# A change to a kernel

A Trainium2 kernel in raw Bass. Each change is traced through the code before it is run; then its result is given, and at the end why.

## The inputs

From the reference program:

~~~python
D_MODEL = 1024
BATCH = 1
SEQ = 1024
DEPTH = 1
N_ATT_HEADS = 8
ATT_HEAD_DIM = 128
KV_LORA = 256
IDX_HEADS = 8
IDX_DIM = 64
TOPK_MAX = 256
Q_BLOCK = 128
N_RET_HEADS = 4
RET_QK_DIM = 128
RET_V_DIM = 256
RET_CHUNK = 128
N_GROUPS = 4
EXPERTS_PER_GROUP = 4
N_EXPERTS = N_GROUPS * EXPERTS_PER_GROUP
EXPERT_FF = 256
TOP_K_EXPERTS = 2
EPS = 1e-6
ATT_Q_W = N_ATT_HEADS * ATT_HEAD_DIM
RET_QK_W = N_RET_HEADS * RET_QK_DIM
RET_V_W = N_RET_HEADS * RET_V_DIM
SPLITS = (ATT_Q_W, KV_LORA, IDX_HEADS * IDX_DIM, IDX_DIM, IDX_HEADS,
          RET_QK_W, RET_QK_W, RET_V_W, RET_V_W, D_MODEL, D_MODEL)
IN_WIDTH = sum(SPLITS)
kernel_name = "hybrid_dsa_retention_hmoe_block"
_drawn_inputs = setup_inputs
def setup_inputs(seed: int = 0) -> dict:
    key = jax.random.key(seed)
    ks = jax.random.split(key, 24)
    L = DEPTH
    f32 = jnp.float32
    def nrm(k, shape, fan_in):
        return jax.random.normal(k, shape, f32) * (fan_in ** -0.5)
    def gain(k, shape):
        return 1.0 + 0.02 * jax.random.normal(k, shape, f32)
    return {
        "x": jax.random.normal(ks[0], (BATCH, SEQ, D_MODEL), f32),
        "norm1_g": gain(ks[1], (L, D_MODEL)),
        "w_in": nrm(ks[2], (L, D_MODEL, IN_WIDTH), D_MODEL),
        "kv_norm_g": gain(ks[3], (L, KV_LORA)),
        "w_kv_up": nrm(ks[4], (L, KV_LORA, 2 * ATT_HEAD_DIM), KV_LORA),
        "q_norm_g": gain(ks[5], (L, ATT_HEAD_DIM)),
        "k_norm_g": gain(ks[6], (L, ATT_HEAD_DIM)),
        "idx_k_norm_g": gain(ks[7], (L, IDX_DIM)),
        "ret_norm_g": gain(ks[8], (L, N_RET_HEADS, RET_V_DIM)),
        "w_att_branch": nrm(ks[9], (L, ATT_Q_W, D_MODEL), ATT_Q_W),
        "w_ret_branch": nrm(ks[10], (L, RET_V_W, D_MODEL), RET_V_W),
        "w_out": nrm(ks[11], (L, D_MODEL, D_MODEL), D_MODEL),
        "norm2_g": gain(ks[12], (L, D_MODEL)),
        "w_group_router": nrm(ks[13], (L, D_MODEL, N_GROUPS), D_MODEL),
        "b_group_router": 0.01 * jax.random.normal(ks[14], (L, N_GROUPS), f32),
        "w_expert_router": nrm(ks[15], (L, D_MODEL, N_EXPERTS), D_MODEL),
        "b_expert_router": 0.01 * jax.random.normal(ks[16], (L, N_EXPERTS), f32),
        "w_exp_gate": nrm(ks[17], (L, N_EXPERTS, D_MODEL, EXPERT_FF), D_MODEL),
        "w_exp_up": nrm(ks[18], (L, N_EXPERTS, D_MODEL, EXPERT_FF), D_MODEL),
        "w_exp_down": nrm(ks[19], (L, N_EXPERTS, EXPERT_FF, D_MODEL), EXPERT_FF),
    }
def setup_inputs(seed=0):
    import zlib
    import numpy as np
    out = dict(_drawn_inputs(seed))
    spreads = {}
    factors = {'kv_norm_g': 4.135,
     'q_norm_g': 4.737,
     'k_norm_g': 7.95,
     'ret_norm_g': 21.436,
     'b_group_router': 15.638,
     'b_expert_router': 45.068,
     'norm2_g': 6.763}
    for name, (base, spread) in spreads.items():
        noise = np.random.default_rng([zlib.crc32(name.encode()), seed]).standard_normal(out[name].shape)
        drawn = base * np.exp(spread * noise) if base else spread * noise
        out[name] = __import__('jax').numpy.asarray(drawn.astype(out[name].dtype))
    for name, factor in factors.items():
        out[name] = (out[name] * factor).astype(out[name].dtype)
    return out
~~~

## The kernel

This version passes the check below. Parts that the changes do not touch are left out, as marked.

~~~python
from contextlib import ExitStack
import numpy as np
import concourse.bass as bass
from concourse import mybir
ALU = mybir.AluOpType
ACT = mybir.ActivationFunctionType
F32 = mybir.dt.float32
F32R = mybir.dt.float32r
I32 = mybir.dt.int32
U32 = mybir.dt.uint32
X = mybir.AxisListType.X
P = 128
S = 1024
D = 1024
NT = S // P
KT = D // P
HA, DH = 8, 128
# ... lines 18 to 20 left out
HR, DK, DV = 4, 128, 256
NG, EPG, NE, FF = 4, 4, 16, 256
# ... lines 23 to 25 left out
BANK = 512
# ... lines 27 to 37 left out
K_ID = 0
K_REL = K_ID + P
# ... lines 40 to 49 left out
NTILE = S * 2 // P + NE - 1
NX = 4
K_SI = K_TI + 32
K_TOK = K_SI + HA
K_IO = K_TOK + 2 * NT
K_END = K_IO + P
NGAIN = 21
GAMMA = [1.0 - 2.0 ** (-5.0 - h) for h in range(HR)]
GC = [g ** P for g in GAMMA]
def constants():
    c = np.zeros((P, K_END), np.float64)
    p = np.arange(P)[:, None]
    i = np.arange(P)[None, :]
    c[:, K_ID:K_ID + P] = p == i
    c[:, K_REL:K_REL + S] = np.arange(S)[None, :] - p
    c[:, K_CAUS:K_CAUS + P] = np.where(i <= p, 0.0, -BIG)
    for h, g in enumerate(GAMMA):
        c[:, K_RM + h * P:K_RM + (h + 1) * P] = np.where(p <= i, g ** -(p + 1.0), 0.0) * DK ** -0.5
        c[:, K_QD + h] = g ** (np.arange(P) + 1.0)
        c[:, K_KD + h] = g ** (P - 1.0 - np.arange(P)) * DK ** -0.5
    c[:, K_TRI:K_TRI + P] = p < i
    c[:, K_THR:K_THR + NE * NT] = np.tile(np.arange(NT) * float(P), NE)[None, :]
    e = np.arange(NE)
    c[:, K_EXC:K_EXC + NE * NE] = (e[None, :] < e[:, None]).astype(np.float64).reshape(1, -1)
    c[:, K_P16:K_P16 + NE] = NE - e
# ... lines 75 to 81 stand in the diff
    def __init__(self, full, free):
        self.full, self.free = full, free
        self.count = [0] * 8
        self.released = [None] * 8
        self.at = {}
    def use(self, name, bank, n=1):
        before = sorted({self.released[b] for b in range(bank, bank + n)} - {None})
        self.count[bank] += 1
        for b in range(bank, bank + n):
            self.released[b] = (bank, self.count[bank])
        self.at[name] = (bank, self.count[bank], before)
    def col(self, name):
        return self.at[name][0] * BANK
    def wait_free(self, eng, name):
        for b, n in self.at[name][2]:
            eng.wait_ge(self.free[b], n)
    def wait_full(self, eng, name):
        eng.wait_ge(self.full[self.at[name][0]], self.at[name][1])
    def wait_read(self, eng, name):
        eng.wait_ge(self.free[self.at[name][0]], self.at[name][1])
    def filled(self, inst, name):
        inst.then_inc(self.full[self.at[name][0]], 1)
    def read(self, inst, name):
        inst.then_inc(self.free[self.at[name][0]], 1)
class Seq:
    def __init__(self, eng, sem):
        self.eng, self.sem, self.n = eng, sem, 0
    def mark(self, inst):
        self.n += 1
        inst.then_inc(self.sem, 1)
    def wait(self):
        self.eng.wait_ge(self.sem, self.n)
# ... lines 114 to 116 left out
class Step:
    def __init__(self, n):
        self.n, self.half, self.parity = n, n // 2, n % 2
    def __add__(self, d):
        return Step(self.n + d)
    def __sub__(self, d):
        return Step(self.n - d)
    def reached(self, n):
        return self.n >= n
def each_step(work, last):
    for i in range(last + 1):
        work(Step(i))
def program(nc, w, scratch, out):
    ctx = ExitStack()
    with ctx:
        def sem(name):
            return ctx.enter_context(nc.semaphore(name))
        base = (nc.sbuf_base + 63) // 64 * 64
        place = [base]
        def sb(name, shape, dt=F32, at=None):
            n = 4 * int(np.prod(shape[1:]))
            off = place[0] if at is None else at
            if at is None:
                place[0] += (n + 31) // 32 * 32
            assert off + n <= nc.sbuf_usable_end, (name, off + n, nc.sbuf_usable_end)
            return nc.alloc_sbuf_tensor_at(name, shape, dt, offset=off)
        cst = sb("cst", [P, K_END])
        gains = sb("gains", [P, 64])
        small = sb("small", [P, 512])
        slot = sb("slot", [P, 2, NT], U32)
# ... lines 147 to 152 stand in the diff
        NR, NH = 4, 4
        wr_at = place[0]
        w_raw = [sb(f"w_raw{i}", [P, BANK]) for i in range(NR)]
        w_hi = [sb(f"w_hi{i}", [P, BANK], F32R) for i in range(NH)]
# ... lines 157 to 161 left out
        kT_hi = sb("kT_hi", [P, S], F32R)
# ... lines 163 to 165 left out
        r1 = place[0]
        ps = ctx.enter_context(nc.psum_tensor("ps", [P, 8 * BANK], F32))
        def r1t(name, shape, off, dt=F32):
            return sb(name, shape, dt, at=r1 + 4 * off)
# ... lines 170 to 199 left out
        qT_lo = [[sb(f"qT_lo{2 * i + g}", [P, 4, P], F32R, at=at) for g, at in enumerate(pair)] for i, pair in enumerate(
            [(wr_at + 4 * BANK * (NR - 1), wr_at + 4 * BANK * (NR + NH - 1)),
             (wr_at + 4 * BANK * (NR + 2 * NH - 1), r1 + 4 * 18432)])]
        prob = [r1t(f"prob{i}", [P, S], 4096 + i * S) for i in range(4)]
        pT = r1t("pT", [P, NT, 2, 4 * P], 8192)
        aT = [r1t(f"aT{i}", [P, HA, P], 16384 + i * D) for i in range(2)]
        sig = [r1t(f"sig{i}", [P, 4, S], i * 4096) for i in range(4)]
        a_raw = [sb(f"a_raw{i}", [P, S], at=v_at + i * 4096) for i in range(2)]
        a_hi = [sb(f"a_hi{i}", [P, S], F32R, at=dist_at + i * 4096) for i in range(2)]
        a_lo = [sb(f"a_lo{i}", [P, S], F32R, at=dist_at + 8192 + i * 4096) for i in range(2)]
        h_sb = r1t("h_sb", [P, NT, D], 0)
# ... lines 211 to 214 left out
        lgT = r1t("lgT", [NG + NE, S], 17760)
        lgt = r1t("lgt", [P, NT, NG + NE], 17592)
        n2T = sb("n2T", [P, NT, D], at=nt_at)
        n2sq = sb("n2sq", [P, D], at=dist_at + 4 * 2048)
        rs = sb("rs", [P, 16, NT * NE], at=dist_at)
# ... lines 220 to 225 stand in the diff
        e_x = [sb(f"e_x{i}", [P, D], at=nt_at + 8 * W3 + i * 4 * D if i < 2 else wr_at + 16 * W3 + 16 * D + 16 * FF + (i - 2) * 4 * D)
               for i in range(NX)]
        e_y = [sb(f"e_y{i}", [P, D], at=nt_at + 8 * W3 + 8 * D + i * 4 * D) for i in range(2)]
        e_hi = [sb(f"e_hi{i}", [P, W3], F32R, at=wr_at + i * 4 * W3) for i in range(2)]
        e_lo = [sb(f"e_lo{i}", [P, W3], F32R, at=wr_at + (2 + i) * 4 * W3) for i in range(2)]
        e_at = wr_at + 16 * W3
        x_hi = [sb(f"x_hi{i}", [P, KT, P], F32R, at=e_at + i * 4 * D) for i in range(2)]
        x_lo = [sb(f"x_lo{i}", [P, KT, P], F32R, at=e_at + (2 + i) * 4 * D) for i in range(2)]
        gated = sb("gated", [P, FF], at=e_at + 16 * D)
# ... lines 235 to 248 stand in the diff
        free = [sem(f"bank_free{b}") for b in range(8)]
        w_in = [sem(f"w_in{i}") for i in range(NR)]
        hi_ready, lo_ready, chunk_used = sem("hi_ready"), sem("lo_ready"), sem("chunk_used")
        s_dve, s_act, s_pool = sem("dve_seq"), sem("act_seq"), sem("pool_seq")
        sq_done, rstd1, xn_done, nhi_done = sem("sq_done"), sem("rstd1"), sem("xn_done"), sem("nhi_done")
        kv_sq, kv_rstd, ckv_n, k_sq, k_rstd, k_n = (sem(n) for n in ("kv_sq", "kv_rstd", "ckv_n", "k_sq", "k_rstd", "k_n"))
        gains_done, relu_used, dist_done = sem("gains_done"), sem("relu_used"), sem("dist_done")
        qi_hi_done, ki_hi_done = sem("qi_hi_done"), sem("ki_hi_done")
        kT_hi_done, qT_hi_done = sem("kT_hi_done"), sem("qT_hi_done")
        q0_stored, q0_squares, q1_stored, q_squares = sem("q0_stored"), sem("q0_squares"), sem("q1_stored"), sem("q_squares")
        sT_done, state_done, ret_stored = sem("sT_done"), sem("state_done"), sem("ret_stored")
        o_mu, o_var, o_rstd, o_done = sem("o_mu"), sem("o_var"), sem("o_rstd"), sem("o_done")
        q_in, q_scaled = [sem(f"q_in{i}") for i in range(2)], sem("q_scaled")
        mx_done, ex_done, p_done = sem("mx_done"), sem("ex_done"), sem("p_done")
        att_stored = [sem(f"att_stored{i}") for i in range(2)]
        a_in = [sem(f"a_in{i}") for i in range(2)]
        a_hi_ready, a_lo_ready = sem("a_hi_ready"), sem("a_lo_ready")
        mixed, mix_hi, mix_lo = sem("mixed"), sem("mix_hi"), sem("mix_lo")
        xres_in, h_stored = [sem(f"xres_in{t}") for t in range(NT)], sem("h_stored")
        rt_in, h_half_sq, h_sq, h_rstd, n2_done, n2_stored = (sem(n) for n in ("rt_in", "h_half_sq", "h_sq", "h_rstd", "n2_done", "n2_stored"))
        g_shift, g_exp, e_shift, e_exp = (sem(n) for n in ("g_shift", "g_exp", "e_shift", "e_exp"))
        chosen, ranked, owner_done = sem("chosen"), sem("ranked"), sem("owner_done")
        hot_done, token_done = sem("hot_done"), sem("token_done")
        ew_in = [[sem(f"ew_in{i}{j}") for j in range(3)] for i in range(2)]
        ex_in = [sem(f"ex_in{i}") for i in range(NX)]
        ehi_done, elo_done = [sem(f"ehi_done{j}") for j in range(3)], [sem(f"elo_done{j}") for j in range(3)]
        exT_full, exT_hi, exT_lo = sem("exT_full"), sem("exT_hi"), sem("exT_lo")
# ... lines 276 to 283 stand in the diff
        blocks = [
            ("kv", "R", [cols(wi, C_KV, KVL, 0), cols(wi, C_KI, DI + HI, KVL)]),
            ("qi", "C", [cols(wi, C_QI, BANK)]),
        ]
# ... lines 288 to 301 left out
        number = {name: i for i, (name, _, _) in enumerate(blocks)}
# ... lines 303 to 308 left out
        bk = Banks(full, free)
# ... lines 310 to 312 left out
        for half in range(2):
# ... lines 314 to 320 left out
        for half in range(2):
# ... lines 322 to 327 left out
        for half in range(2):
# ... lines 329 to 357 left out
        for g in range(2):
            bk.use(("qT", 0, g), 6 + g)
        for m in range(STEPS + 6):
            if m < STEPS:
                bk.use(("lg", m), 2 * (m % 2), 2)
            if 2 <= m < STEPS + 2:
                for i in range((m - 2) // HA // 4 + 1):
                    bk.use(("pT", m - 2, i), 4 + i)
            if pv_at(m) and pv_at(m)[2] == 0:
                bk.use(("pv", *pv_at(m)[:2]), 6)
            if q_turned_at(m):
                bk.use(("qT", *q_turned_at(m)), 7)
        for name in [b[0] for b in blocks[10:]]:
            use_block(name)
        for t in range(NT):
            bk.use(("n2T", t), 2 * (t % 2), 2)
        for g in range(2):
            bk.use(("rt", g), 4 + g)
# ... lines 376 to 381 stand in the diff
            return ps[:, c:c + n]
        def used(c):
            i, k = chunks[c]
            if k == KT - 1:
# ... lines 386 to 388 left out
        def tile_at(i):
            return i.half + i.parity * ((NTILE + 1) // 2)
# ... lines 391 to 394 left out
        def _(sp):
# ... lines 396 to 402 left out
            for t in range(NT):
                sp.dma_start(xin[:, t, :], w["x"][t * P:(t + 1) * P, :]).then_inc(x_in[t], 16)
                if t == 3:
                    sp.dma_start(cst[:], w["cst"]).then_inc(const_in, 16)
# ... lines 407 to 412 left out
            def load_q(t):
                if t >= 2:
                    bk.wait_full(sp, ("qT", t - 2, 1))
                    sp.dma_start(qrow[t % 2][:].rearrange("p h d -> p (h d)"),
                                 q_dram[t * P:(t + 1) * P, :]).then_inc(q_in[t % 2], 16)
                    return
                bk.wait_full(sp, ("ro", HR - 2 + t, 3))
                sp.dma_start(qrow[t][:, 0:4].rearrange("p h d -> p (h d)"),
                             q_dram[t * P:(t + 1) * P, 0:BANK]).then_inc(q_in[t], 16)
# ... lines 422 to 437 left out
            for n, (name, k) in enumerate(act_chunks):
# ... lines 439 to 441 left out
                src = att_dram if name[:2] == "ba" else ret_dram
# ... lines 443 to 450 left out
                        sp.dma_start(xres[:, t, :], w["x"][t * P:(t + 1) * P, :]).then_inc(xres_in[t], 16)
            sp.dma_start(g2b[:], w["norm2_g"].partition_broadcast(P)).then_inc(rt_in, 16)
            sp.dma_start(w_rt[:], w["w_rt"].rearrange("(k p) n -> p k n", p=P)).then_inc(rt_in, 16)
# ... lines 454 to 460 stand in the diff
            def load_expert(i):
                n = tile_at(i)
                e = sp.value_load(owner[0:1, n:n + 1], min_val=0, max_val=NE - 1)
                b = i.parity
                new = {"cond": sp.value_load(fresh[0:1, n:n + 1], min_val=0, max_val=1)} if i.reached(2) else {}
                for j in range(2):
                    if i.reached(2):
                        sp.wait_ge(elo_done[j], i.n - 1)
                    for at, src in ((0, w["w_gate"]), (FF, w["w_up"])):
                        rows = src[bass.ds(e * D, D), :].rearrange("(p k) f -> p (k f)", p=P)[:, j * 1024:(j + 1) * 1024]
                        sp.dma_start(e_raw[b][:, j * 2048 + at * 4:j * 2048 + at * 4 + 1024], rows, **new).then_inc(ew_in[b][j], 16)
                    if not i.reached(2) and i.n == 1 and j == 0:
                        sp.wait_ge(ex_in[0], 16)
                if i.reached(2):
                    sp.wait_ge(elo_done[2], i.n - 1)
# ... lines 476 to 492 stand in the diff
            def three(out, a, b, first, last, skip=False):
                mm(out, a[0], b[0], start=first, stop=False, skip_group_check=skip)
                mm(out, a[0], b[1], start=False, stop=False, skip_group_check=skip)
                return mm(out, a[1], b[0], start=False, stop=last, skip_group_check=skip)
            def gemm(name):
                i = number[name]
                kind = blocks[i][1]
                width = sum(p[2] for p in blocks[i][2])
                for k in range(KT):
# ... lines 502 to 505 left out
                    if kind == "A":
# ... lines 507 to 649 left out
            for m in range(STEPS + 6):
# ... lines 651 to 674 left out
                if pv_at(m):
                    t, g, part = pv_at(m)
# ... lines 677 to 700 left out
            for t in range(NT):
                pe.wait_ge(n2_done, t + 1)
                bk.wait_free(pe, ("n2T", t))
                for k in range(KT):
                    last = tr(ps[:, bk.col(("n2T", t)) + k * P:bk.col(("n2T", t)) + (k + 1) * P], xres[:, t, k * P:(k + 1) * P], ident)
                bk.filled(last, ("n2T", t))
# ... lines 707 to 714 left out
            bk.filled(last, ("lgt",))
# ... lines 716 to 718 left out
            mm(bank(name, (NT + 1) * NE), ones[:], o_pre[:], start=True, stop=False, skip_group_check=True)
            bk.filled(mm(bank(name, NT * NE), cst[:, K_TRI:K_TRI + P], rs[:, 7, :], start=False, stop=True, skip_group_check=True), name)
            pe.wait_ge(hot_done, 1)
            name = ("token",)
            bk.wait_free(pe, name)
            for n in range(2 * NT):
# ... lines 725 to 730 stand in the diff
                    pe.wait_ge(exT_lo, i.n)
                for k in range(KT):
                    last = tr(ps[:, B_XT + k * P:B_XT + (k + 1) * P], e_x[i.n % NX][:].rearrange("s (p k) -> s k p", k=KT)[:, k, :], ident)
                last.then_inc(exT_full, 1)
            def gate_up(i):
                b = i.parity
                pe.wait_ge(exT_lo, i.n + 1)
                if i.reached(1):
                    pe.wait_ge(gu_read, i.n)
                for k in range(KT):
                    if k % 4 == 0:
                        pe.wait_ge(elo_done[k // 4], i.n + 1)
                    wk = [e[b][:, k // 4 * 2048:(k // 4 + 1) * 2048].rearrange("p (a k f) -> p k a f", a=2, f=FF)[:, k % 4]
                          for e in (e_hi, e_lo)]
                    last = three(ps[:, B_GU:B_GU + 2 * FF].rearrange("p (a f) -> p a f", a=2),
                                 (x_hi[b][:, k, :], x_lo[b][:, k, :]), wk, k == 0, k == KT - 1)
                last.then_inc(gu_full, 1)
            def turn_act(i):
                pe.wait_ge(gu_read, i.n + 1)
                if i.reached(1):
                    pe.wait_ge(eaT_lo, i.n)
                for k in range(2):
                    last = tr(ps[:, B_AT + k * P:B_AT + (k + 1) * P], arow[:].rearrange("s (p k) -> s k p", k=2)[:, k, :], ident)
                last.then_inc(eaT_full, 1)
            def down(i):
                b = i.parity
                pe.wait_ge(eaT_lo, i.n + 1)
                pe.wait_ge(elo_done[2], i.n + 1)
                if i.reached(1):
                    pe.wait_ge(ey_read, i.n)
                for n in range(2):
                    for k in range(2):
                        ws = slice(4096 + k * D + n * BANK, 4096 + k * D + (n + 1) * BANK)
                        last = three(ps[:, B_Y + n * BANK:B_Y + (n + 1) * BANK], (at_hi[:, k, :], at_lo[:, k, :]),
# ... lines 765 to 770 stand in the diff
                if not (i + 1).reached(NTILE):
                    turn_rows(i + 1)
                if not i.reached(NTILE):
                    gate_up(i)
                if i.reached(1):
                    down(i - 1)
            each_step(work, NTILE)
        @block.scalar
        def _(act):
            seq = Seq(act, s_act)
            A = nc.scalar.activation
# ... lines 782 to 875 left out
            def out_q(b):
# ... lines 877 to 884 left out
                for t in range(2 * b, NT):
                    bk.wait_read(act, (f"q{b}", t))
                    act.dma_start(q_dram[t * P:(t + 1) * P, b * BANK:(b + 1) * BANK], places[t]).then_inc(q1_stored if b else q0_stored, 16)
            def square_q0():
                for t in range(NT):
                    for h in range(4):
                        col = S_QR + HA * t + h
                        inst = A(junk2[:, h % 2 * P:(h % 2 + 1) * P], qst0[t][:, h * DH:(h + 1) * DH], ACT.Square,
                                 accum_out=small[:, col:col + 1])
                        if h == 3:
                            inst.then_inc(q0_squares, 1)
# ... lines 896 to 913 left out
            def out_phase2(h):
                if h:
                    act.wait_ge(full[7], bk.at[("rT", h - 1, 1, 1)][1])
                for i in range(4):
                    name = ("ro", h, i)
                    bk.wait_full(act, name)
                    for s in range(2):
                        c = 2 * i + s
                        inst = A(ro[:, c, :], bank(name)[:, s * DV:(s + 1) * DV], ACT.Identity,
# ... lines 923 to 950 left out
            def out_block(name):
                ahead(name)
                kind, i = name[:-1], int(name[-1])
# ... lines 954 to 1027 left out
            for t in range(NT):
                bk.wait_read(act, ("wo0", t))
                A(n2sq[:, 0:BANK], h_sb[:, t, 0:BANK], ACT.Square, accum_out=small[:, 280 + t:281 + t]).then_inc(h_half_sq, 1)
                act.wait_ge(h_half_sq, t + 1)
            for t in range(NT):
                bk.wait_read(act, ("wo1", t))
                A(n2sq[:, BANK:], h_sb[:, t, BANK:], ACT.Square, accum_out=small[:, 296 + t:297 + t]).then_inc(h_sq, 1)
# ... lines 1035 to 1042 left out
            for g in range(2):
                name = ("rt", g)
                bk.wait_full(act, name)
                bk.read(A(lgT[:, g * BANK:(g + 1) * BANK], bank(name)[0:NG + NE, :], ACT.Identity, bias=b_rt[:]), name)
            act.wait_ge(g_shift, 1)
            A(rs[:, 15, 64:64 + NT * NG], rs[:, 15, 64:64 + NT * NG], ACT.Exp).then_inc(g_exp, 1)
            act.wait_ge(e_shift, 1)
            A(rs[:, 8, 0:NT], rs[:, 8, 0:NT], ACT.Exp).then_inc(e_exp, 1)
            def w_part(i, j):
                b = i.parity
                act.wait_ge(ew_in[b][j], (32, 32, 16)[j] * (i.half + 1))
                if i.reached(2):
# ... lines 1055 to 1057 left out
            def x_part(i):
                act.wait_ge(exT_full, i.n + 1)
                if i.reached(2):
                    act.wait_ge(gu_full, i.n - 1)
                nc.scalar.copy(x_hi[i.parity][:].rearrange("p k q -> p (k q)"), ps[:, B_XT:B_XT + D]).then_inc(exT_hi, 1)
# ... lines 1063 to 1069 stand in the diff
                    act.wait_ge(eaT_full, i.n)
                    if i.reached(2):
                        act.wait_ge(ey_full, i.n - 1)
                    nc.scalar.copy(at_hi[:].rearrange("p k q -> p (k q)"), ps[:, B_AT:B_AT + FF]).then_inc(eaT_hi, 1)
                if not (i + 1).reached(NTILE):
# ... lines 1075 to 1078 left out
                if i.reached(1):
                    act.wait_ge(gu_read, i.n)
                A(gated[:], ps[:, B_GU:B_GU + FF], ACT.Silu).then_inc(gu_silu, 1)
                if not (i + 1).reached(NTILE):
                    w_part(i + 1, 2)
            each_step(work, NTILE - 1)
            act.wait_ge(eaT_full, NTILE)
            act.wait_ge(ey_full, NTILE - 1)
            nc.scalar.copy(at_hi[:].rearrange("p k q -> p (k q)"), ps[:, B_AT:B_AT + FF]).then_inc(eaT_hi, 1)
        @block.vector
        def _(dve):
# ... lines 1090 to 1111 left out
            V.tensor_reduce(small[:, 24:32], sq[:, :, KVL:KVL + DI], X, ALU.add).then_inc(kv_sq, 1)
# ... lines 1113 to 1116 left out
            V.tensor_tensor(kvrows[:, :, 0:KVL], kvrows[:, :, 0:KVL], small[:, 32:40].unsqueeze(2).to_broadcast([P, NT, KVL]), ALU.mult).then_inc(ckv_n, 1)
# ... lines 1118 to 1130 left out
            V.tensor_reduce(small[:, 48:56], ksq, X, ALU.add).then_inc(k_sq, 1)
            dve.wait_ge(k_rstd, 1)
            V.tensor_tensor(kvu[:, :, 0:DH], kvu[:, :, 0:DH], small[:, 56:64].unsqueeze(2).to_broadcast([P, NT, DH]), ALU.mult).then_inc(k_n, 1)
            n = 0
            for t in range(2, NT):
                nk = (t + 1) * P
                sc = dist[:, tile_off(t):tile_off(t) + nk]
                for h in range(HI):
# ... lines 1139 to 1145 left out
                    else:
                        V.scalar_tensor_tensor(sc, relu[n % 2][:, :nk], wv, sc, ALU.mult, ALU.add).then_inc(relu_used, 1)
# ... lines 1148 to 1150 left out
            def out_phase1(h):
# ... lines 1152 to 1157 left out
                for c in range(1, NT - 1):
                    inst = V.scalar_tensor_tensor(state[:, c, :], state[:, c - 1, :], GC[h], state[:, c, :], ALU.mult, ALU.add)
                    if c == NT - 2:
                        inst.then_inc(state_done, 1)
                    else:
                        seq(inst)
            def out_phase2(h):
                dve.wait_ge(o_rstd, h + 1)
                for c in range(NT):
                    inst = V.tensor_scalar(ro[:, c, :], ro[:, c, :], small[:, 104 + c:105 + c], small[:, 120 + c:121 + c], ALU.add, ALU.mult)
                seq(inst)
                V.tensor_tensor(ro[:], ro[:], gate[:, :, h % 2 * DV:(h % 2 + 1) * DV], ALU.mult).then_inc(o_done, 1)
            def out_q1():
                for t in range(NT):
# ... lines 1172 to 1174 left out
                    V.tensor_reduce(small[:, S_QR + HA * t + 4:S_QR + HA * (t + 1)], q_sq[t % 2][:], X, ALU.add).then_inc(q_squares, 1)
# ... lines 1176 to 1186 left out
            for t in range(NT):
                nk = (t + 1) * P
                sc = dist[:, tile_off(t):tile_off(t) + nk]
                if nk <= TOPK:
                    seq(V.tensor_scalar(sc, cst[:, K_REL:K_REL + nk], float(-t * P), None, ALU.add))
                    V.tensor_tensor(sc[:, t * P:], sc[:, t * P:], cst[:, K_CAUS:K_CAUS + P], ALU.add).then_inc(dist_done, 1)
# ... lines 1193 to 1202 left out
                V.scalar_tensor_tensor(sc, cst[:, K_REL:K_REL + nk], float(-t * P), sc, ALU.add, ALU.add).then_inc(dist_done, 1)
# ... lines 1204 to 1240 left out
            def a_part(n):
# ... lines 1242 to 1244 left out
                V.tensor_tensor(a_lo[n % 2][:], a_raw[n % 2][:], a_hi[n % 2][:].bitcast(F32), ALU.subtract).then_inc(a_lo_ready, 1)
            def mix(m):
                if m < 16:
                    f, hs = m // 2, slice(m % 2 * BANK, (m % 2 + 1) * BANK)
                    sr = sig[2 + f // 4][:, f % 4, hs]
                    V.tensor_tensor(sr, sr, sig[f // 4][:, f % 4, hs], ALU.add).then_inc(mixed, 1)
                if m >= 1:
# ... lines 1252 to 1254 left out
                    V.tensor_tensor(n_lo[:, f, hs], sig[2 + f // 4][:, f % 4, hs], n_hi[:, f, hs].bitcast(F32),
                                    ALU.subtract).then_inc(mix_lo, 1)
# ... lines 1257 to 1272 left out
            def norm2(t):
                dve.wait_ge(h_rstd, t + 1)
                V.scalar_tensor_tensor(xres[:, t, :], h_sb[:, t, :], small[:, 288 + t:289 + t], g2b[:], ALU.mult, ALU.mult).then_inc(n2_done, 1)
            for bi in range(2):
                for t in range(NT):
# ... lines 1278 to 1282 left out
                    bk.read(V.tensor_tensor(h_sb[:, t, cs], xres[:, t, cs], bank(name), ALU.add), name)
# ... lines 1284 to 1286 left out
                        bk.wait_read(dve, ("wo1", t - 3))
                        norm2(t - 3)
            for t in range(NT - 3, NT):
                bk.wait_read(dve, ("wo1", t))
# ... lines 1291 to 1296 stand in the diff
            bk.wait_read(dve, name)
            def r(i, n=NT * NE):
                return rs[:, i, 0:n]
            def r3(i, n=NE):
                return rs[:, i, 0:NT * n].rearrange("p (t e) -> p t e", e=n)
            def wide(a, n=NE):
                return a.unsqueeze(2).to_broadcast([P, NT, n])
            gl, el = lgt[:, :, 0:NG], lgt[:, :, NG:]
            g_prob = rs[:, 15, 64:64 + NT * NG].rearrange("p (t g) -> p t g", g=NG)
            def first_of_max(dst, src, top, pri, n):
                seq(V.tensor_reduce(top, src, X, ALU.max))
                seq(V.tensor_tensor(dst, src, wide(top, n), ALU.is_equal))
                seq(V.tensor_tensor(dst, dst, cst[:, pri:pri + n].unsqueeze(1).to_broadcast([P, NT, n]), ALU.mult))
                seq(V.tensor_reduce(r(15, NT), dst, X, ALU.max))
                seq(V.tensor_tensor(dst, dst, wide(r(15, NT), n), ALU.is_equal))
            first_of_max(r3(0, NG), gl, r(9, NT), K_P4, NG)
            V.tensor_tensor(g_prob, gl, wide(r(9, NT), NG), ALU.subtract).then_inc(g_shift, 1)
            seq(V.tensor_scalar(r(2, NT * NG), r(0, NT * NG), 1.0, BIG, ALU.subtract, ALU.mult))
# ... lines 1315 to 1322 left out
            V.tensor_tensor(r(8, NT), r(11, NT), r(10, NT), ALU.subtract).then_inc(e_shift, 1)
            seq(V.tensor_tensor(r(7), r(4), r(6), ALU.add))
            for t in range(NT):
                inst = V.tensor_tensor(o_pre[:, (t + 1) * NE:(t + 2) * NE], o_pre[:, t * NE:(t + 1) * NE], r3(7)[:, t, :], ALU.add)
                seq(inst) if t < NT - 1 else inst.then_inc(chosen, 1)
# ... lines 1328 to 1346 left out
            seq(V.tensor_scalar(small[:, 352:368], small[:, 352:368], float(P), None, ALU.mult))
            V.tensor_tensor(r3(5), ps[:, c:c + NT * NE].rearrange("p (t e) -> p t e", e=NE),
                            small[:, 352:368].unsqueeze(1).to_broadcast([P, NT, NE]), ALU.add).then_inc(ranked, 1)
            dve.wait_ge(ranked, 1)
            for j, oh in ((0, 4), (1, 6)):
                seq(V.tensor_tensor(r(oh), r(oh), r(5), ALU.mult))
                seq(V.tensor_reduce(small[:, 416 + 8 * j:424 + 8 * j], r3(oh), X, ALU.add))
            seq(V.tensor_copy(slot[:].rearrange("p j t -> p (j t)"), small[:, 416:432]))
            NS = 2 * NT
            at_least = rs[:, 0:4, :].rearrange("p a n -> p (a n)").rearrange("p (s i) -> p s i", i=32)
            tile_hot = rs[:, 4:8, :].rearrange("p a n -> p (a n)").rearrange("p (s i) -> p s i", i=32)
            seq(V.tensor_scalar(r(14, NS), small[:, 416:432], 1.0 / P, None, ALU.mult))
            seq(V.tensor_tensor(at_least, r(14, NS).unsqueeze(2).to_broadcast([P, NS, 32]),
                                cst[:, K_TI:K_TI + 32].unsqueeze(1).to_broadcast([P, NS, 32]), ALU.is_ge))
            seq(V.tensor_reduce(r(9, NS), at_least, X, ALU.add))
            seq(V.tensor_scalar(r(9, NS), r(9, NS), -1.0, float(P), ALU.add, ALU.mult))
            seq(V.tensor_tensor(r(10, NS), small[:, 416:432], r(9, NS), ALU.subtract))
            V.tensor_tensor(hot[:], r(10, NS).unsqueeze(2).to_broadcast([P, NS, P]),
                            cst[:, K_IO:K_IO + P].unsqueeze(1).to_broadcast([P, NS, P]), ALU.is_equal)
            seq(V.memset(tile_hot, 0.0))
# ... lines 1367 to 1373 stand in the diff
            dve.wait_ge(e_exp, 1)
            seq(V.tensor_scalar(r(13, NT), r(8, NT), 1.0, None, ALU.add))
            seq(V.reciprocal(r(13, NT), r(13, NT)))
# ... lines 1377 to 1382 stand in the diff
                ws = slice(j * 2048, (j + 1) * 2048)
                V.tensor_tensor(e_lo[b][:, ws], e_raw[b][:, ws], e_hi[b][:, ws].bitcast(F32), ALU.subtract).then_inc(elo_done[j], 1)
            def x_part(i):
                dve.wait_ge(exT_hi, i.n + 1)
                V.tensor_tensor(x_lo[i.parity][:].rearrange("p k q -> p (k q)"), ps[:, B_XT:B_XT + D],
                                x_hi[i.parity][:].rearrange("p k q -> p (k q)").bitcast(F32), ALU.subtract).then_inc(exT_lo, 1)
            def a_part2(i):
                dve.wait_ge(eaT_hi, i.n + 1)
                V.tensor_tensor(at_lo[:].rearrange("p k q -> p (k q)"), ps[:, B_AT:B_AT + FF],
                                at_hi[:].rearrange("p k q -> p (k q)").bitcast(F32), ALU.subtract).then_inc(eaT_lo, 1)
            def rows_out(i):
# ... lines 1394 to 1405 stand in the diff
                if not (i + 1).reached(NTILE):
                    x_part(i + 1)
                    w_part(i + 1, 0)
                dve.wait_ge(gu_silu, i.n + 1)
                if i.reached(1):
                    dve.wait_ge(eaT_full, i.n)
                V.tensor_tensor(arow[:], gated[:], ps[:, B_GU + FF:B_GU + 2 * FF], ALU.mult).then_inc(gu_read, 1)
                if i.reached(1):
                    rows_out(i - 1)
                if not (i + 1).reached(NTILE):
                    w_part(i + 1, 2)
# ... lines 1417 to 1429 stand in the diff
            G = nc.gpsimd
            nhalf = small[:, 500:501]
            seq(G.memset(nhalf, -0.5))
            def rstd(dst, src, n, width, last=None):
                seq(G.tensor_scalar(dst, src, 1.0 / width, EPS, ALU.mult, ALU.add))
                inst = G.tensor_tensor(dst, dst, nhalf.to_broadcast([P, n]), ALU.pow)
                if last is None:
                    seq(inst)
                else:
                    inst.then_inc(*last)
            def lo(c):
# ... lines 1441 to 1445 left out
                G.tensor_tensor(w_lo[c % NH][:, :width], w_raw[c % NR][:, :width], w_hi[c % NH][:, :width].bitcast(F32),
                                ALU.subtract).then_inc(lo_ready, 1)
# ... lines 1448 to 1487 left out
            def run_states(h, cs):
                for i in range(4):
                    bk.wait_read(pool, ("kvs", h, i))
                for c in cs:
                    seq(G.tensor_scalar(stmp[:], state[:, c - 1, :], GC[h], 0.0, ALU.mult, ALU.add))
                    inst = G.tensor_tensor(state[:, c, :], state[:, c, :], stmp[:], ALU.add)
                    if c == NT - 2:
                        inst.then_inc(state_done, 1)
# ... lines 1496 to 1498 left out
            def means(h):
                for i in range(4):
                    bk.wait_read(pool, ("ro", h, i))
                G.tensor_scalar(small[:, 104:112], small[:, 96:104], -1.0 / DV, 0.0, ALU.mult, ALU.add).then_inc(o_mu, 1)
# ... lines 1503 to 1506 left out
            def norm_rows(cs):
                for c in cs:
                    inst = G.tensor_scalar(ro[:, c, :], ro[:, c, :], small[:, 104 + c:105 + c], small[:, 120 + c:121 + c], ALU.add, ALU.mult)
                seq(inst)
            def gate_rows(h):
                G.tensor_tensor(ro[:], ro[:], gate[:, :, h % 2 * DV:(h % 2 + 1) * DV], ALU.mult).then_inc(o_done, 1)
# ... lines 1513 to 1542 left out
            for b in blocks[10:]:
                ahead(b[0])
            for t in range(NT):
                pool.wait_ge(h_half_sq, t + 1)
# ... lines 1547 to 1555 stand in the diff
                if i.reached(NX):
                    pool.wait_ge(exT_full, i.n - NX + 1)
                n = tile_at(i)
# ... lines 1559 to 1566 stand in the diff
                if not i.reached(NTILE):
                    pool.wait_ge(ehi_done[1], i.n + 1)
                    G.tensor_tensor(e_lo[i.parity][:, 2048:4096], e_raw[i.parity][:, 2048:4096], e_hi[i.parity][:, 2048:4096].bitcast(F32),
# ... lines 1570 to 1588 stand in the diff
    nc = bacc.Bacc("TRN2", target_bir_lowering=False, num_devices=1)
    arrays, w = {}, {}
    shapes = {
        "x": ("x", (S, D)), "w_in": ("w_in", (D, C_GR + D)),
# ... lines 1593 to 1596 left out
    for name, (src, shape) in shapes.items():
        arrays[f"in_{name}"] = np.ascontiguousarray(inputs[src]).reshape(shape)
    arrays["in_w_rt"] = np.concatenate([np.asarray(inputs["w_group_router"]).reshape(D, NG),
                                        np.asarray(inputs["w_expert_router"]).reshape(D, NE)], axis=1)
    arrays["in_b_rt"] = np.concatenate([np.asarray(inputs["b_group_router"]).reshape(NG),
                                        np.asarray(inputs["b_expert_router"]).reshape(NE)])
    arrays["in_cst"] = constants()
    g = {n: np.asarray(inputs[n], np.float32).reshape(-1) for n in inputs if n.endswith("_g")}
    arrays["in_gains"] = np.ascontiguousarray(np.concatenate([
        g["norm1_g"].reshape(KT, P), g["kv_norm_g"].reshape(2, P), g["k_norm_g"].reshape(1, P),
# ... lines 1607 to 1616 stand in the diff
~~~

## The check

Each version is built for the chip and then run in the instruction-level simulator with its race detector on. The run must end, and the outputs must be finite and agree with the reference within bounds. A version can fail by a data race, a semaphore race, a deadlock, NaN or inf, wrong values, a read of memory that it has not written, or a refusal by the build. The simulator fills memory that was never written with NaN and refuses most reads of bytes that still belong to an earlier tile. The race detector takes semaphore waits and drains, with what follows from them, as order. Queue order serves between TensorE's matmuls and transposes, except in the row-tile case below; on another engine it does not order a compute instruction's write after an earlier compute instruction's read, whatever the distance. It also counts as data races, when nothing orders them, two engines on one PSUM bank and 32-partition quadrant, reads included; two matmuls from different row tiles of one tiling mode into one bank and quadrant; and two Pool instructions in which different Q7 cores both read or both write the same 16 partitions, the cores being counted from each operand's start partition. A wait on an engine's compute instruction covers its earlier compute instructions. Most reads of SBUF or PSUM bytes last written under another tensor's name are refused, padding included.

## Change 1, to the kernel above

~~~diff
--- before.py
+++ after.py
@@ -75,7 +75,7 @@
     c[:, K_P4:K_P4 + NG] = NG - np.arange(NG)
     c[:, K_TI:K_TI + 32] = np.arange(32)
     c[:, K_SI:K_SI + HA] = 2.0 ** (np.arange(HA) + 1.0)
-    c[:, K_TOK:K_TOK + 2 * NT] = np.tile(np.arange(NT) * float(P), 2)[None, :] + p
+    c[:, K_TOK:K_TOK + 2 * NT] = np.tile(np.arange(NT) * float(P), 2)[None, :] + p + 1
     c[:, K_IO:K_IO + P] = i
     return c.astype(np.float32)
 class Banks:
@@ -147,6 +147,9 @@
         owner = sb("owner", [P, 32], I32)
         fresh = sb("fresh", [P, 32], I32)
         token = sb("token", [P, 32], U32)
+        dest = sb("dest", [P, 32], U32)
+        pad_row = sb("pad_row", [P, 1])
+        p_slot = small[:, 432:464]
         nt_at = place[0]
         n_hi = sb("n_hi", [P, KT, S], F32R)
         n_lo = sb("n_lo", [P, KT, S], F32R)
@@ -220,6 +223,9 @@
         o_pre = sb("o_pre", [P, (NT + 1) * NE], at=dist_at + 16 * 4 * NT * NE)
         ones = sb("ones", [P, P], at=dist_at + 4 * 4240)
         tile_tok = sb("tile_tok", [P, 2 * NT, 32], F32R, at=dist_at + 4 * 4 * NT * NE)
+        tile_p = sb("tile_p", [P, 2 * NT, 2, 32], F32R, at=r1 + 4 * 17760)
+        p_hi = sb("p_hi", [P, 2 * NT], F32R, at=r1 + 4 * 18784)
+        p_lo = sb("p_lo", [P, 2 * NT], F32R, at=r1 + 4 * 18800)
         hot = sb("hot", [P, 2 * NT, P], F32R, at=dist_at + 4 * (16 * NT * NE + (NT + 1) * NE))
         W3 = 3 * 4 * BANK
         e_raw = [sb(f"e_raw{i}", [P, W3], at=nt_at + i * 4 * W3) for i in range(2)]
@@ -235,14 +241,11 @@
         arow = sb("arow", [P, FF], at=e_at + 16 * D + 4 * FF)
         at_hi = sb("at_hi", [P, 2, P], F32R, at=e_at + 16 * D + 8 * FF)
         at_lo = sb("at_lo", [P, 2, P], F32R, at=e_at + 16 * D + 12 * FF)
-        t_h = [sb(f"t_h{t}", [P, D], at=nt_at + 4 * W3 + t * 4 * D) if t < 6 else r1t(f"t_h{t}", [P, D], 15424 + (t - 6) * D)
-               for t in range(NT)]
-        t_y = [[sb(f"t_y{i}{j}", [P, D], at=nt_at + (2 * i + j) * 4 * D) for j in range(2)] for i in range(3)]
         ident = cst[:, K_ID:K_ID + P]
         G1, GKV, GK, GKI, GRT, GQ = 0, 8, 10, 11, 12, 20
         S_QR = 432
-        q_dram, att_dram, ret_dram, h_dram = scratch["q"], scratch["att"], scratch["ret"], scratch["h"]
-        n2_dram, y_dram = scratch["n2"], scratch["y"]
+        q_dram, att_dram, ret_dram = scratch["q"], scratch["att"], scratch["ret"]
+        n2_dram = scratch["n2"]
         const_in, up_in = sem("const_in"), sem("up_in")
         x_in = [sem(f"x_in{t}") for t in range(NT)]
         full = [sem(f"bank_full{b}") for b in range(8)]
@@ -276,8 +279,7 @@
         gu_full, gu_silu, gu_read = sem("gu_full"), sem("gu_silu"), sem("gu_read")
         eaT_full, eaT_hi, eaT_lo = sem("eaT_full"), sem("eaT_hi"), sem("eaT_lo")
         ey_full, ey_read, ey_out = sem("ey_full"), sem("ey_read"), [sem(f"ey_out{i}") for i in range(2)]
-        ty_in, th_in = [sem(f"ty_in{i}") for i in range(3)], sem("th_in")
-        t_half, t_sum, t_out = sem("t_half"), sem("t_sum"), sem("t_out")
+        dest_done, p_done2 = sem("dest_done"), sem("p_done2")
         def cols(src, c0, n, at=0):
             return (src, c0, n, at)
         wi = w["w_in"]
@@ -376,6 +378,7 @@
         bk.use(("lgt",), 6)
         bk.use(("rank",), 6)
         bk.use(("token",), 7)
+        bk.use(("p_slot",), 6)
         B_XT, B_GU, B_AT, B_Y = 0, 2 * BANK, 3 * BANK, 4 * BANK
         def bank(name, n=BANK):
             c = bk.col(name)
@@ -454,7 +457,9 @@
             sp.dma_start(b_rt[:], w["b_rt"].unsqueeze(1)).then_inc(rt_in, 16)
             for t in range(NT):
                 bk.wait_read(sp, ("wo1", t))
-                sp.dma_start(h_dram[t * P:(t + 1) * P, :], h_sb[:, t, :]).then_inc(h_stored, 16)
+                sp.dma_start(out[t * P:(t + 1) * P, :], h_sb[:, t, :]).then_inc(h_stored, 16)
+                if t == 0:
+                    sp.dma_start(out[S:S + P, :], h_sb[:, t, :]).then_inc(h_stored, 16)
                 sp.wait_ge(n2_done, t + 1)
                 sp.dma_start(n2_dram[t * P:(t + 1) * P, :], xres[:, t, :]).then_inc(n2_stored, 16)
             sp.wait_ge(owner_done, 1)
@@ -476,17 +481,8 @@
                 rows = w["w_down"][bass.ds(e * FF, FF), :].rearrange("(p k) n -> p (k n)", p=P)
                 sp.dma_start(e_raw[b][:, 4096:], rows, **new).then_inc(ew_in[b][2], 16)
             each_step(load_expert, NTILE - 1)
-            sp.wait_ge(h_stored, 16 * NT)
-            for j in range(3):
-                sp.wait_ge(elo_done[j], NTILE - 1)
-            for t in range(NT):
-                if t == 6:
-                    sp.wait_ge(exT_full, NTILE)
-                sp.dma_start(t_h[t][:], h_dram[t * P:(t + 1) * P, :]).then_inc(th_in, 16)
-            for t in range(NT):
-                sp.wait_ge(t_sum, t + 1)
-                sp.dma_start(out[t * P:(t + 1) * P, :], t_h[t][:]).then_inc(t_out, 16)
-            sp.wait_ge(t_out, 16 * NT)
+            for i in range(2):
+                sp.wait_ge(ey_out[i], 16 * ((NTILE + 1 - i) // 2))
         @block.tensor
         def _(pe):
             mm, tr = nc.tensor.matmul, nc.tensor.transpose
@@ -725,6 +721,14 @@
                 last = mm(bank(name, 32), hot[:, n, :], tile_tok[:, n, :],
                           start=n == 0, stop=n == 2 * NT - 1)
             bk.filled(last, name)
+            def slot_weights():
+                name = ("p_slot",)
+                pe.wait_ge(p_done2, 1)
+                bk.wait_free(pe, name)
+                for n in range(2 * NT):
+                    last = mm(bank(name, 64), hot[:, n, :], tile_p[:, n].rearrange("p a i -> p (a i)"),
+                              start=n == 0, stop=n == 2 * NT - 1)
+                bk.filled(last, name)
             def turn_rows(i):
                 pe.wait_ge(ex_in[i.n % NX], 16 * (i.n // NX + 1))
                 if i.reached(1):
@@ -765,6 +769,7 @@
                                      (e_hi[b][:, ws], e_lo[b][:, ws]), k == 0, k == 1)
                 last.then_inc(ey_full, 1)
             turn_rows(Step(0))
+            slot_weights()
             def work(i):
                 if i.reached(1):
                     turn_act(i - 1)
@@ -1063,7 +1068,7 @@
             for j in range(3):
                 w_part(Step(0), j)
             act.wait_ge(n2_stored, 16 * NT)
-            act.wait_ge(h_stored, 16 * NT)
+            act.wait_ge(h_stored, 16 * (NT + 1))
             x_part(Step(0))
             def work(i):
                 if i.reached(1):
@@ -1291,6 +1296,7 @@
                 norm2(t)
             seq(V.memset(o_pre[:, 0:NE], 0.0))
             seq(V.memset(ones[:], 1.0))
+            seq(V.tensor_scalar(pad_row[:], cst[:, K_REL:K_REL + 1], -1.0, float(S + 1), ALU.mult, ALU.add))
             name = ("lgt",)
             bk.wait_full(dve, name)
             bk.read(V.tensor_copy(lgt[:].rearrange("p t e -> p (t e)"), bank(name, NT * (NG + NE))), name)
@@ -1367,7 +1373,11 @@
             seq(V.tensor_tensor(tile_hot[:, :, 0:31], at_least[:, :, 0:31], at_least[:, :, 1:32], ALU.subtract))
             V.tensor_tensor(tile_tok[:], tile_hot, cst[:, K_TOK:K_TOK + NS].unsqueeze(2).to_broadcast([P, NS, 32]), ALU.mult).then_inc(hot_done, 1)
             bk.wait_full(dve, ("token",))
-            V.tensor_copy(token[:], bank(("token",), 32)).then_inc(token_done, 1)
+            V.tensor_scalar(token[:], bank(("token",), 32), -1.0, 0.0, ALU.add, ALU.max).then_inc(token_done, 1)
+            bk.read(V.tensor_copy(small[:, 384:416], bank(("token",), 32)), ("token",))
+            bk.wait_read(dve, ("token",))
+            seq(V.tensor_scalar(small[:, 464:496], small[:, 384:416], 0.0, pad_row[:], ALU.is_equal, ALU.mult))
+            V.scalar_tensor_tensor(dest[:], small[:, 464:496], -1.0, small[:, 384:416], ALU.add, ALU.add).then_inc(dest_done, 1)
             dve.wait_ge(g_exp, 1)
             seq(V.tensor_reduce(r(12, NT), g_prob, X, ALU.add))
             seq(V.reciprocal(r(12, NT), r(12, NT)))
@@ -1377,6 +1387,20 @@
             p1, p2 = small[:, 304:312], small[:, 312:320]
             seq(V.tensor_tensor(p1, r(12, NT), r(13, NT), ALU.mult))
             seq(V.tensor_tensor(p2, p1, r(8, NT), ALU.mult))
+            both = small[:, 304:320]
+            seq(V.tensor_copy(p_hi[:], both))
+            seq(V.tensor_tensor(p_lo[:], both, p_hi[:].bitcast(F32), ALU.subtract))
+            spot = rs[:, 8:12, :].rearrange("p a n -> p (a n)").rearrange("p (s i) -> p s i", i=32)
+            seq(V.memset(spot, 0.0))
+            seq(V.tensor_tensor(spot[:, :, 0:31], at_least[:, :, 0:31], at_least[:, :, 1:32], ALU.subtract))
+            for j, part in enumerate((p_hi, p_lo)):
+                inst = V.tensor_tensor(tile_p[:, :, j, :], spot, part[:].bitcast(F32).unsqueeze(2).to_broadcast([P, NS, 32]), ALU.mult)
+            inst.then_inc(p_done2, 1)
+            def slot_weights():
+                name = ("p_slot",)
+                bk.wait_full(dve, name)
+                seq(V.tensor_copy(p_slot, bank(name, 32)))
+                seq(V.tensor_tensor(p_slot, p_slot, bank(name, 64)[:, 32:], ALU.add))
             def w_part(i, j):
                 b = i.parity
                 dve.wait_ge(ehi_done[j], i.n + 1)
@@ -1394,12 +1418,14 @@
                 dve.wait_ge(ey_full, i.n + 1)
                 if i.reached(2):
                     dve.wait_ge(ey_out[i.parity], 16 * i.half)
-                V.tensor_copy(e_y[i.parity][:], ps[:, B_Y:B_Y + D]).then_inc(ey_read, 1)
+                n = tile_at(i)
+                V.tensor_scalar(e_y[i.parity][:], ps[:, B_Y:B_Y + D], p_slot[:, n:n + 1], None, ALU.mult).then_inc(ey_read, 1)
             dve.wait_ge(n2_stored, 16 * NT)
-            dve.wait_ge(h_stored, 16 * NT)
+            dve.wait_ge(h_stored, 16 * (NT + 1))
             w_part(Step(0), 0)
             w_part(Step(0), 2)
             x_part(Step(0))
+            slot_weights()
             def work(i):
                 if i.reached(1):
                     a_part2(i - 1)
@@ -1417,13 +1443,6 @@
             each_step(work, NTILE - 1)
             a_part2(Step(NTILE - 1))
             rows_out(Step(NTILE - 1))
-            dve.wait_ge(th_in, 16 * NT)
-            for t in range(NT):
-                dve.wait_ge(ty_in[t % 3], 32 * (t // 3 + 1))
-                y0, y1 = (y[:] for y in t_y[t % 3])
-                V.scalar_tensor_tensor(t_h[t][:], y0, small[:, 304 + t:305 + t], t_h[t][:], ALU.mult, ALU.add).then_inc(t_half, 1)
-                dve.wait_ge(t_half, t + 1)
-                V.scalar_tensor_tensor(t_h[t][:], y1, small[:, 312 + t:313 + t], t_h[t][:], ALU.mult, ALU.add).then_inc(t_sum, 1)
         @block.gpsimd
         def _(pool):
             seq = Seq(pool, s_pool)
@@ -1547,9 +1566,13 @@
                 pool.wait_ge(h_sq, t + 1)
                 seq(G.tensor_tensor(small[:, 288 + t:289 + t], small[:, 280 + t:281 + t], small[:, 296 + t:297 + t], ALU.add))
                 rstd(small[:, 288 + t:289 + t], small[:, 288 + t:289 + t], 1, D, (h_rstd, 1))
-            def store_y(i):
+            def add_rows(i):
                 pool.wait_ge(ey_read, i.n + 1)
-                pool.dma_start(y_dram[tile_at(i) * P:(tile_at(i) + 1) * P, :], e_y[i.parity][:]).then_inc(ey_out[i.parity], 16)
+                if i.reached(1):
+                    pool.wait_ge(ey_out[(i - 1).parity], 16 * ((i - 1).half + 1))
+                n = tile_at(i)
+                G.indirect_dma_start(out=out, out_offset=bass.IndirectOffsetOnAxis(ap=dest[:, n:n + 1], axis=0),
+                                     in_=e_y[i.parity][:], in_offset=None, compute_op=ALU.add).then_inc(ey_out[i.parity], 16)
             def gather_rows(i):
                 if i.reached(NTILE):
                     return
@@ -1559,8 +1582,9 @@
                 G.indirect_dma_start(out=e_x[i.n % NX][:], out_offset=None, in_=n2_dram,
                                      in_offset=bass.IndirectOffsetOnAxis(ap=token[:, n:n + 1], axis=0)).then_inc(ex_in[i.n % NX], 16)
             pool.wait_ge(token_done, 1)
+            pool.wait_ge(dest_done, 1)
             pool.wait_ge(n2_stored, 16 * NT)
-            pool.wait_ge(h_stored, 16 * NT)
+            pool.wait_ge(h_stored, 16 * (NT + 1))
             for i in range(NX):
                 gather_rows(Step(i))
             def work(i):
@@ -1570,19 +1594,13 @@
                                     ALU.subtract).then_inc(elo_done[1], 1)
                 gather_rows(i + NX)
                 if i.reached(2):
-                    store_y(i - 2)
+                    add_rows(i - 2)
             each_step(work, NTILE)
-            store_y(Step(NTILE - 1))
+            add_rows(Step(NTILE - 1))
             for i in range(2):
                 pool.wait_ge(ey_out[i], 16 * ((NTILE + 1 - i) // 2))
             for j in range(3):
                 pool.wait_ge(elo_done[j], NTILE)
-            for t in range(NT):
-                if t >= 3:
-                    pool.wait_ge(t_sum, t - 2)
-                for j in range(2):
-                    G.indirect_dma_start(out=t_y[t % 3][j][:], out_offset=None, in_=y_dram,
-                                         in_offset=bass.IndirectOffsetOnAxis(ap=slot[:, j, t:t + 1], axis=0)).then_inc(ty_in[t % 3], 16)
 def kernel(**inputs):
     import concourse.bacc as bacc
     from concourse.bass_utils import run_bass_kernel_spmd as run
@@ -1607,10 +1625,9 @@
         np.tile(g["idx_k_norm_g"], 2).reshape(1, P), g["ret_norm_g"].reshape(KT, P), g["q_norm_g"].reshape(1, P)]).T)
     for name, a in arrays.items():
         w[name[3:]] = nc.dram_tensor(name, a.shape, F32, kind="ExternalInput").ap()
-    out = nc.dram_tensor("out", (S, D), F32, kind="ExternalOutput").ap()
-    scratch = {n: nc.dram_tensor(f"{n}_dram", (S, D), F32, kind=SCRATCH).ap() for n in ("q", "att", "ret", "h", "n2")}
-    scratch["y"] = nc.dram_tensor("y_dram", (NTILE * P, D), F32, kind=SCRATCH).ap()
+    out = nc.dram_tensor("out", (S + P, D), F32, kind="ExternalOutput").ap()
+    scratch = {n: nc.dram_tensor(f"{n}_dram", (S, D), F32, kind=SCRATCH).ap() for n in ("q", "att", "ret", "n2")}
     program(nc, w, scratch, out)
     r = run(nc, [arrays], core_ids=[0])
-    return r.results[0]["out"].reshape(1, S, D)
+    return r.results[0]["out"][:S].reshape(1, S, D)
 SCRATCH = "Internal"
~~~

### Trace

1. Hunks in order.
- `K_TOK` gains `+ 1`.
- `dest`, `pad_row`, `p_slot = small[:, 432:464]`, `tile_p`, `p_hi` and `p_lo` are new. `t_h`, `t_y`, `h_dram` and `y_dram` go.
- Semaphores `ty_in`, `th_in`, `t_half`, `t_sum`, `t_out` go; `dest_done` and `p_done2` come.
- `("p_slot",)` is used on bank 6, after `("lgt",)` and `("rank",)`.
- SP stores h into `out`, with an extra store to rows S..S+127. Its tail becomes waits on `ey_out`.
- PE gains `slot_weights` after `turn_rows(Step(0))`.
- ACT, DVE and Pool wait for `16 * (NT + 1)` on `h_stored`.
- DVE computes `pad_row`, `token`, `dest` and `tile_p`, copies `p_slot`, and scales `e_y`. Its combining loop goes.
- Pool's `store_y` becomes the accumulating scatter `add_rows`; its final gathers go.
- `out` has S+P rows, sliced to S at return.

2. Are the indices right? `K_TOK` now holds token+1, at most 1024. An empty slot sums to 0. `token` is max(v-1, 0), hence a valid row. `K_REL` column 0 is -p, so `pad_row` = p + 1025. An empty slot gives `dest` = p+1025-1+0 = 1024+p; a filled slot gives 0-1+v, the token. The largest is 1151, inside S+P = 1152 rows.

3. Are destinations unique within one scatter? The Trainium skill's DMA page says a repeated index in one accumulating scatter loses additions. A tile belongs to one expert, and the two choices of a token are different experts. Pads differ by partition. All 128 rows are distinct.

4. Can two scatters overlap? The same page says nothing holds the bytes between an accumulate's read and write. At i=1 Pool waits `ey_out[0]` >= 16, at i=2 `ey_out[1]` >= 16, at i=30 `ey_out[1]` >= 240. Each is the full count of the preceding scatter. At most one is in flight, so no other increment can meet these waits.

5. Is `out` initialised before the first add? SP issues NT+1 = 9 stores on `h_stored`; Pool waits for 144 before its gathers, hence before every scatter. Rows 1024..1151 come from the t=0 extra store. SP's tail waits are 16*16 = 256 and 16*15 = 240, matching 16 even and 15 odd scatters.

6. `tile_p` takes 16*2*32 = 1024 floats at r1 offset 17760, ending at 18784, exactly where `lgT` lay. `p_hi` and `p_lo` follow to 18816, below 18944 where the fourth `qT_lo` ends. `lgT`'s last reader is the transpose filling `("lgt",)`, which DVE waited on. DVE writes `tile_p` in full, all 32 columns of both halves, before `p_done2`.

7. Are the sources live? `at_least` is rs rows 0..3, unwritten by the printed tail. `spot` is rows 8..11; row 8 is last read by `p2`, which is sequenced. Rows 12 and 13 are not touched. `p_hi`, `p_lo` and the memset are each waited through `seq`. The order (j, t) of `both` matches `small[:, 416:432]`, from which `hot` is built. Splitting into high and low parts preserves the weights.

8. Does `hot` survive until PE's later read? It lies at `dist_at` + 8768 to + 16960 bytes. The lines placing `dist_at` are left out. `e_hi[1]` is the likely overlap. ACT's `x_part(1)` waits `exT_full` >= 2, which PE reaches in `turn_rows(1)`, after `slot_weights`. Whether that precedes `w_part(1, ...)` stands in lines 1075 to 1078, left out. No printed line shows a clash.

9. Operands: `rows_out` reads one PSUM tensor and a `[P, 1]` scalar in SBUF. The `p_slot` add has one PSUM input and one SBUF input. The matmul writes 64 columns of one bank. All are legal. Columns 384:416 and 464:496 of `small` avoid `nhalf` at 500. `bk.read` then `bk.wait_read` orders the copy of `("token",)` before its use in `dest`.

10. Bank release for `p_slot`. PE runs `bk.wait_free(pe, ("p_slot",))`. `Banks.use` recorded `released[6]` = (6, c), with c the count of `("rank",)`. So PE waits `free[6]` >= c. Only `Banks.read` raises `free`. `("lgt",)` is released by `bk.read(V.tensor_copy(lgt...` and brings it to c-1. Who releases `("rank",)`?

11. The last read of that bank is `V.tensor_tensor(r3(5), ps[:, c:c + NT * NE]...).then_inc(ranked, 1)`, which raises `ranked`, not `free[6]`. DVE then waits on `ranked`, not through `wait_read`. Before the change nothing used bank 6 through `Banks` after `("rank",)`, so this missing release was harmless. The old token copy likewise raised only `token_done`; the change adds `bk.read` for the token, and none for the rank. Lines 1328 to 1346 are left out and could hold a release on the earlier read of the counts; it would be early, as the printed read comes later.

12. With the printed release set, PE stops at `free[6]` >= c after `turn_rows(0)`. DVE passes `x_part(0)` and stops in `bk.wait_full(dve, ("p_slot",))`. ACT's `x_part(1)` lacks `exT_full` = 2. Pool's `add_rows(0)` lacks `ey_read`, and SP's loads run out of `elo_done`. No instruction left can raise `free[6]`.

13. Apart from that wait, is the new handshake acyclic? `p_done2` precedes DVE's `w_part(0, 0)`; `dest_done` needs only the token matmuls; `turn_rows(0)` precedes PE's `slot_weights`, so `x_part(0)` is fed. Only the bank-6 release breaks it.

14. Weighing: index arithmetic, scatter order, initialisation and placement hold on the printed lines. The unreleased bank 6 would stop every schedule. The doubt is an unseen `bk.read` of `("rank",)`. The forecast is a hang at PE's `slot_weights`.

Verdict before the run: it deadlocks (chance of passing: 42 in 100).

### Result

The version deadlocked.

~~~text
DeadlockException: Deadlock detected!
simulate(): machine quiescent with 47 timeline(s) still parked — deadlock:
  core 0 I-12733: parked on SemWait { wait: SyncWait { sync_type: semaphore, id: 219, ant_name: Some("exT_full"), wait_mode: sem_ge_imm, wait_value: Some(2), wait_reg: None }, receive_overhead_ns: 8 }
  core 0 I-15534: parked on SemWait { wait: SyncWait { sync_type: semaphore, id: 116, ant_name: Some("bank_full6"), wait_mode: sem_ge_imm, wait_value: Some(63), wait_reg: None }, receive_overhead_ns: 7 }
  core 0 I-16602: parked on SemWait { wait: SyncWait { sync_type: semaphore, id: 214, ant_name: Some("ehi_done1"), wait_mode: sem_ge_imm, wait_value: Some(2), wait_reg: None }, receive_overhead_ns: 35 }
[cut]
~~~

## Trying a fix

Step 12 found it: DVE's `bank_full6` >= 63 awaits `p_slot`; ACT lacks `exT_full` 2, Pool `ehi_done1` 2; PE's own line is cut. `p_done2` follows DVE's wait on `ranked`, so it already orders the bank; the added `wait_free` goes. Separately, in case `w_part(Step(0), 0)` overwrites `hot`, DVE's `slot_weights()` goes ahead of it.

~~~diff
--- before.py
+++ after.py
@@ -725,5 +725,4 @@
                 name = ("p_slot",)
                 pe.wait_ge(p_done2, 1)
-                bk.wait_free(pe, name)
                 for n in range(2 * NT):
                     last = mm(bank(name, 64), hot[:, n, :], tile_p[:, n].rearrange("p a i -> p (a i)"),
@@ -1423,8 +1422,8 @@
             dve.wait_ge(n2_stored, 16 * NT)
             dve.wait_ge(h_stored, 16 * (NT + 1))
+            slot_weights()
             w_part(Step(0), 0)
             w_part(Step(0), 2)
             x_part(Step(0))
-            slot_weights()
             def work(i):
                 if i.reached(1):
~~~

PE now needs only `p_done2`, which DVE raises after the last read of the rank bank. DVE takes `p_slot` before `w_part(Step(0), 0)` writes `e_lo[0]`, so PE's reads of `hot` come first. No cycle arises: `turn_rows(0)` needs only Pool's gather, and Pool needs nothing DVE does later. The remaining risk is the placement of `tile_p` or the accumulating scatter, neither reached so far. Chance of passing: 77 in 100.

The patched version passed the check.

The run passes, so it confirms the `wait_free` removal as a cure: `p_done2` orders the bank. Moving `slot_weights()` was not tested alone; it guesses at `dist_at` and gives up `w_part(Step(0), 0)` beside PE's matmuls. Releasing `("rank",)` by `bk.read` would also do. Two forecast corrections: `tile_p` was already written before `p_done2`; Pool later needs DVE's `ey_read`. The patched version was not run on a chip.

## Why change 1 failed

The rule is in the code: `wait_free` is met only by `Banks.read` increments, and a last reader that signals only another semaphore leaves it unmet. In the starting kernel the read was harmless, since no later `Banks` user of bank 6 asked for its release. A chip would hang too, as the Trainium skill's page on debugging hangs lists unsatisfiable semaphore waits as a cause (not run).

The trace in hindsight. Steps 10 and 11 decided it: the recorded release of bank 6 is that of `("rank",)`, and its last printed read increments only `ranked`.

Step 12 is false on Pool: "Pool's `add_rows(0)` lacks `ey_read`". Pool calls `add_rows` only from i = 2, and at i = 1 it first meets `pool.wait_ge(ehi_done[1], i.n + 1)`, which is `ehi_done1` >= 2, as the message shows.

Step 11 left open a release of `("rank",)` in lines 1328 to 1346; the deadlock, and the pass once the wait was gone, make that unlikely. Step 8 rested partly on left-out lines for `dist_at` and `e_hi[1]`. The patched version moved DVE's `slot_weights()` ahead of the write to `e_lo[0]`, so its pass does not show whether `hot` was safe in the old order. The trace named no second fault, and the runs showed none.

To carry over. When a change adds a new user of a PSUM bank through a release counter, find the instruction that increments that counter for the bank's previous user. A last user that signals only by another semaphore leaves the new wait unmet.
